# A change to a kernel

A Trainium2 kernel in Tile for eight cores. Each change is traced through the code before it is run; then its result is given, and at the end why.

## The inputs

From the reference program:

~~~python
D_MODEL = 2048
BATCH = 1
SEQ = 1024
DEPTH = 1
N_MIXERS = 2
EPS = 1e-6
CONV_WIDTH = 3
CONV_DIM = D_MODEL
GLA_HEADS = 4
GLA_KEY_DIM = D_MODEL // 2
GLA_VAL_DIM = D_MODEL
GLA_HEAD_K = GLA_KEY_DIM // GLA_HEADS
GLA_HEAD_V = GLA_VAL_DIM // GLA_HEADS
GLA_GATE_RANK = 16
GATE_LOGIT_NORMALIZER = 16.0
GLA_CHUNK = 64
GLA_IN_DIM = 2 * GLA_KEY_DIM + 2 * GLA_VAL_DIM + GLA_GATE_RANK
kernel_name = "hybrid_shortconv_gla_interleaved"
_drawn_inputs = setup_float32
def setup_float32(seed: int = 0) -> dict:
    key = jax.random.key(0)
    ks = jax.random.split(key, 16)
    nrm = lambda k, shape, s: jax.random.normal(k, shape, jnp.float32) * s
    return {
        "x": nrm(ks[0], (BATCH, SEQ, D_MODEL), 1.0),
        "norm0_w": 1.0 + nrm(ks[1], (D_MODEL,), 0.02),
        "conv0_w_in": nrm(ks[2], (D_MODEL, 4 * CONV_DIM), D_MODEL ** -0.5),
        "conv0_w_conv": nrm(ks[3], (CONV_DIM, CONV_WIDTH), CONV_WIDTH ** -0.5),
        "conv0_w_out": nrm(ks[4], (CONV_DIM, D_MODEL), CONV_DIM ** -0.5),
        "norm1_w": 1.0 + nrm(ks[5], (D_MODEL,), 0.02),
        "gla1_w_in": nrm(ks[6], (D_MODEL, GLA_IN_DIM), D_MODEL ** -0.5),
        "gla1_w_gk2": nrm(ks[7], (GLA_GATE_RANK, GLA_KEY_DIM), GLA_GATE_RANK ** -0.5),
        "gla1_b_gk2": nrm(ks[8], (GLA_KEY_DIM,), 0.01),
        "gla1_gn_w": 1.0 + nrm(ks[9], (GLA_HEAD_V,), 0.02),
        "gla1_w_out": nrm(ks[10], (GLA_VAL_DIM, D_MODEL), GLA_VAL_DIM ** -0.5),
        "norm_f_w": 1.0 + nrm(ks[11], (D_MODEL,), 0.02),
    }
def setup_float32(seed=0):
    import zlib
    import numpy as np
    out = dict(_drawn_inputs(seed))
    spreads = {}
    factors = {}
    for name, (base, spread) in spreads.items():
        noise = np.random.default_rng([zlib.crc32(name.encode()), seed]).standard_normal(out[name].shape)
        drawn = base * np.exp(spread * noise) if base else spread * noise
        out[name] = __import__('jax').numpy.asarray(drawn.astype(out[name].dtype))
    for name, factor in factors.items():
        out[name] = (out[name] * factor).astype(out[name].dtype)
    return out
def setup_inputs():
    return {k: jnp.asarray(v).astype(jnp.bfloat16) for k, v in setup_float32(0).items()}
~~~

## The kernel

This version passes the check below.

~~~python
import concourse.bass as bass
from concourse import mybir
from concourse.masks import make_identity
from concourse.libnrt import (
    PhysicalAddress,
    get_dma_mask_from_physical,
    logical_to_physical_core_id,
)
F32 = mybir.dt.float32
BF16 = mybir.dt.bfloat16
ACT = mybir.ActivationFunctionType
ALU = mybir.AluOpType
AX = mybir.AxisListType
ENG = mybir.EngineType
R = 8
T = 1024
D = 2048
P = 128
KT = D // P
HT = 512
QT = 256
CW = D // R
PARTS = (1, 1, 1, 1, 1, 1, 1, 2)
EPS = 1e-6
RG = [list(range(8))]
ORDER = (1, 2, 3, 0)
K_OUTER = 12
def input_shard_spec():
    eight = ("core_a", "core_b", "hbm")
    return {"conv0_w_out": (None, eight), "conv0_w_conv": (eight, None)}
def kernel(tc, ins, outs):
    nc = tc.nc
    with tc.manual_schedule(engines={ENG.PE, ENG.DVE, ENG.Activation, ENG.Pool, ENG.SP}):
        _body(tc, nc, ins, outs)
def _body(tc, nc, ins, outs):
    x = ins["x"][0]
    w_in = ins["conv0_w_in"]
    w_out = ins["conv0_w_out"]
    w_conv = ins["conv0_w_conv"]
    n0 = ins["norm0_w"]
    nf = ins["norm_f_w"]
    out = outs[0][0]
    pid = nc.gpsimd.partition_id()
    with (
        tc.sbuf_pool(name="big", bufs=1) as big,
        tc.sbuf_pool(name="wk", bufs=2) as wk,
        tc.sbuf_pool(name="wo", bufs=3) as wob,
        tc.psum_pool(name="ps", bufs=8) as ps,
    ):
        n0_t = wob.tile([1, D], BF16, name="ob")
        n0_f = big.tile([P, KT], F32, name="n0_f")
        wc_t = big.tile([P, 2, 3], BF16, name="wc_t")
        wc_f = big.tile([P, 2, 3], F32, name="wc_f")
        nf_b = big.tile([P, CW], BF16, name="nf_b")
        xT = [big.tile([P, KT, HT], BF16, name=f"xT{h}") for h in range(2)]
        wt = big.tile([P, KT, 4, CW], BF16, name="wt")
        wo = big.tile([P, KT, CW], BF16, name="wo")
        x_own = big.tile([P, T // P, CW], BF16, name="x_own")
        ones = big.tile([P, P], F32, name="ones")
        ident = big.tile([P, P], BF16, name="ident")
        warm = wk.tile([P, HT], BF16, name="warm")
        diag = big.tile([P, P], F32, name="diag")
        r_own = big.tile([P, P], F32, name="r_own")
        xo = wob.tile([P, D], BF16, name="ob")
        one = big.tile([1, 1], BF16, name="one")
        eps_t = big.tile([P, 1], F32, name="eps_t")
        tiny = big.tile([P, 1], F32, name="tiny")
        mhalf = big.tile([P, 1], F32, name="mhalf")
        PIECES = {"A": (0, HT, (0, 1)), "B1": (HT, QT, (0, 1)), "B2a": (HT + QT, QT, (0,)), "B2b": (HT + QT, P, (1,)), "B2c": (HT + QT + P, P, (1,))}
        y = {n: big.tile([P, len(c), t], BF16, name=f"y{n}") for n, (_, t, c) in PIECES.items()}
        ya = {n: big.tile([P, R, len(c), t], BF16, name=f"ya{n}") for n, (_, t, c) in PIECES.items()}
        NT = T // P
        fin = [big.tile([P, R, n, CW // n + 2], BF16, name=f"fin{t}") for t, n in enumerate(PARTS)]
        cu = [big.tile([P, 2 + T], F32, name=f"cu{c}") for c in range(2)]
        r_b = big.tile([P, R, P], F32, name="r_b")
        r2_b = big.tile([P, T], F32, name="r2_b")
        r_f = r_b[:].rearrange("p r f -> p (r f)")
        def new():
            return ps.tile([P, HT], F32, name="mm")
        nc.vector.memset(warm[:], 0.0)
        nc.vector.memset(one[:], 1.0)
        nc.vector.memset(eps_t[:], EPS)
        nc.vector.memset(mhalf[:], -0.5)
        nc.vector.memset(ones[:], 1.0)
        for c in range(2):
            nc.vector.memset(cu[c][:, 0:2], 0.0)
        w_g = w_in.rearrange("k (g c) -> k g c", g=4)
        def load_w(eng, p, j):
            eng.dma_start(
                out=wt[:, j, :, :], in_=w_g[j * P : (j + 1) * P, :, bass.ds(p * CW, CW)]
            )
        def load_x(h, k, n):
            nc.sync.dma_start_transpose(
                out=xT[h][:, k : k + n, :], in_=x[h * HT : (h + 1) * HT, k * P : (k + n) * P]
            )
        nc.sync.dma_start(out=n0_t[:], in_=n0[:].unsqueeze(0))
        pid_act = nc.scalar.partition_id()
        for gs in (slice(1, 3), slice(0, 4, 3)):
            nc.scalar.dma_start(
                out=wt[:, 0, gs, :], in_=w_g[0:P, gs, bass.ds(pid_act * CW, CW)]
            )
        load_w(nc.scalar, pid_act, 2)
        load_x(0, 0, 1)
        load_x(0, 1, 1)
        for k in range(2, KT, 2):
            load_x(0, k, 2)
        for q in range(0, KT, 4):
            load_x(1, q, 4)
        load_w(nc.gpsimd, pid, 1)
        load_w(nc.gpsimd, pid, 3)
        for j in range(4, KT):
            load_w(nc.gpsimd, pid, j)
            if j == 7:
                nc.gpsimd.dma_start(out=xo[:], in_=x[bass.ds(pid * P, P), :])
        make_identity(nc, ident[:])
        with nc.allow_non_contiguous_dma(reason="small"):
            nc.gpsimd.dma_start(out=wc_t[:], in_=w_conv.rearrange("(c p) w -> p c w", p=P))
        pw = new()
        def warm_up(n):
            for _ in range(n):
                nc.tensor.matmul(pw[:], lhsT=warm[:, 0:P], rhs=warm[:], start=True, stop=True)
        warm_up(6)
        pn = new()
        for k in range(KT):
            nc.tensor.matmul(
                pn[:, k : k + 1], lhsT=n0_t[:, k * P : (k + 1) * P], rhs=one[:], start=True, stop=True
            )
        warm_up(2)
        nc.vector.tensor_copy(n0_f[:], pn[:, 0:KT])
        def scale_w(j):
            nc.vector.tensor_scalar(
                out=wt[:, j, :, :], in0=wt[:, j, :, :], scalar1=n0_f[:, j : j + 1],
                scalar2=None, op0=ALU.mult,
            )
        def own_rstd():
            sq = [wk.tile([P, 1], F32, name=n) for n in ("s1", "s2")]
            s3 = wk.tile([P, 1], F32, name="s3")
            for i in range(2):
                junk = wk.tile([P, HT], F32, name="zr")
                nc.scalar.activation(
                    junk[:].bitcast(BF16), xo[:, i * (D // 2) : (i + 1) * (D // 2)], ACT.Square,
                    accum_out=sq[i][:],
                )
            return sq, s3
        def mm_in(pt, g, c, t0, tn, ks):
            h, o = t0 // HT, t0 % HT
            for k in ks:
                nc.tensor.matmul(
                    pt[:, 0:tn], lhsT=wt[:, k, g, c * P : (c + 1) * P], rhs=xT[h][:, k, o : o + tn],
                    start=(k == 0), stop=(k == KT - 1),
                )
        class Mix:
            def __init__(self, c, t0, tn, dst):
                self.c, self.t0, self.tn, self.dst = c, t0, tn, dst
                self.rs, self.r2s = r_f[:, t0 : t0 + tn], r2_b[:, t0 : t0 + tn]
            def tmp(self, n):
                return wk.tile([P, HT], F32, name=n)[:, 0 : self.tn]
            def cc(self, p):
                self.cr = self.tmp("cr")
                nc.vector.tensor_tensor(self.cr, p[:, 0 : self.tn], self.r2s, op=ALU.mult)
            def u(self, p):
                v0, self.v1 = self.tmp("v0"), self.tmp("v1")
                c, tn, o = self.c, self.tn, 2 + self.t0
                v1 = self.v1
                nc.vector.tensor_tensor(cu[c][:, o : o + tn], p[:, 0:tn], self.cr, op=ALU.mult)
                nc.scalar.activation(v0, cu[c][:, o - 2 : o - 2 + tn], ACT.Copy, scale=wc_f[:, c, 0:1])
                nc.vector.scalar_tensor_tensor(
                    v1, cu[c][:, o - 1 : o - 1 + tn], wc_f[:, c, 1:2], v0, op0=ALU.mult, op1=ALU.add
                )
                nc.vector.scalar_tensor_tensor(
                    v1, cu[c][:, o : o + tn], wc_f[:, c, 2:3], v1, op0=ALU.mult, op1=ALU.add
                )
                nc.vector.tensor_tensor(v1, v1, self.rs, op=ALU.mult)
            def z(self, p):
                zr = self.tmp("zr")
                nc.vector.tensor_tensor(zr, p[:, 0 : self.tn], self.rs, op=ALU.mult)
                nc.scalar.activation(zr, zr, ACT.Silu)
                nc.vector.tensor_tensor(self.v1, zr, self.v1, op=ALU.mult)
            def b(self, p):
                for d, lo, n in self.dst:
                    nc.vector.tensor_tensor(
                        d, p[:, lo : lo + n], self.v1[:, lo : lo + n], op=ALU.mult
                    )
            def step(self, g, p):
                (self.b, self.cc, self.u, self.z)[g](p)
            def gates(self, gs):
                for g in gs:
                    p = new()
                    mm_in(p, g, self.c, self.t0, self.tn, range(KT))
                    self.step(g, p)
        def lhs_y(tt, k):
            r, c = k // 2, k % 2
            if tt < 4:
                return ya["A"][:, r, c, tt * P : (tt + 1) * P]
            if tt < 6:
                return ya["B1"][:, r, c, (tt - 4) * P : (tt - 3) * P]
            if c:
                return ya["B2b" if tt == 6 else "B2c"][:, r, 0, :]
            return ya["B2a"][:, r, 0, (tt - 6) * P : (tt - 5) * P]
        def mm_out(po, tt, ks, first, last, lo=0, n=CW):
            for i, k in enumerate(ks):
                nc.tensor.matmul(
                    po[:, 0:n], lhsT=lhs_y(tt, k), rhs=wo[:, k, lo : lo + n],
                    start=(first and i == 0), stop=(last and i == len(ks) - 1),
                )
        def pre_norm(po, tt, i, added):
            w = CW // PARTS[tt]
            s = fin[tt][:, 0, i, :]
            if added:
                rs = po[:, 0:w]
            else:
                rs = wk.tile([P, CW], F32, name="rs")[:, 0:w]
                nc.vector.tensor_tensor(rs, po[:, 0:w], x_own[:, tt, i * w : (i + 1) * w], op=ALU.add)
            junk = wk.tile([P, CW], BF16, name="junk")
            with nc.allow_low_precision(reason="one rounding of the finished partial sum"):
                nc.scalar.activation(junk[:, 0:w], rs, ACT.Square, accum_out=s[:, w : w + 1])
            nc.vector.tensor_tensor(s[:, 0:w], rs, nf_b[:, i * w : (i + 1) * w], op=ALU.mult)
        def finish(tt):
            f = fin[tt]
            w = CW // PARTS[tt]
            s1, s2, s3 = (wk.tile([P, 1], F32, name=n) for n in ("s1", "s2", "s3"))
            nc.vector.tensor_reduce(
                s1[:], f[:, :, :, w : w + 1].rearrange("p r n o -> p (r n) o"), axis=AX.XY, op=ALU.add
            )
            nc.scalar.activation(s2[:], s1[:], ACT.Sqrt, scale=1.0 / D, bias=eps_t[:])
            nc.vector.reciprocal(s3[:], s2[:])
            ob = wob.tile([P, R, CW], BF16, name="ob")
            o_v = out[tt * P : (tt + 1) * P, :].rearrange("p (r c) -> p r c", r=R)
            n = 4 if tt == 7 else 1
            parts = [slice(i * R // n, (i + 1) * R // n) for i in range(n)]
            for h in parts:
                nc.vector.tensor_scalar(
                    ob[:, h, :].rearrange("p r (n c) -> p (r n) c", n=PARTS[tt]),
                    f[:, h, :, 0:w].rearrange("p r n c -> p (r n) c"),
                    s3[:], None, op0=ALU.mult,
                )
            for arm in tc.SwitchCoreId([ENG.SP], 128):
                if arm.logical % R == 0:
                    for h in parts:
                        nc.sync.dma_start(out=o_v[:, h, :], in_=ob[:, h, :])
        for gs in (slice(1, 3), slice(0, 4, 3)):
            nc.vector.tensor_scalar(
                out=wt[:, 0, gs, :], in0=wt[:, 0, gs, :], scalar1=n0_f[:, 0:1], scalar2=None, op0=ALU.mult
            )
        for k in range(1, 9):
            scale_w(k)
        sq, s3 = own_rstd()
        nc.vector.tensor_scalar(s3[:], sq[0][:], sq[1][:], 1.0 / D, op0=ALU.add, op1=ALU.mult)
        nc.vector.tensor_scalar(s3[:], s3[:], EPS, None, op0=ALU.add)
        nc.gpsimd.tensor_tensor(s3[:], s3[:], mhalf[:], op=ALU.pow)
        nc.vector.tensor_scalar(diag[:], ident[:], s3[:], None, op0=ALU.mult)
        for k in range(9, KT):
            scale_w(k)
        nc.vector.tensor_copy(wc_f[:], wc_t[:])
        pt = {(g, c): new() for g in ORDER for c in range(2) if (g, c) != (0, 1)}
        for k in range(K_OUTER):
            for (g, c), t in pt.items():
                mm_in(t, g, c, 0, HT, [k])
            if k == 9:
                pr = new()
                nc.tensor.matmul(pr[:, 0:P], lhsT=ones[:], rhs=diag[:], start=True, stop=True)
                nc.scalar.activation(r_own[:], pr[:, 0:P], ACT.Copy)
                with tc.collective(replica_groups=RG, shared_outs=[r_b[:]], sems=1) as cc:
                    inc = cc.remote_dma_broadcast_einops(
                        r_b[:], r_own[:], remote_sem=cc.sems[0], repeat="R p f -> S p R f"
                    )
                    cc.wait_inc(cc.sems[0], inc, acquire=[r_b[:]])
                for h in range(2):
                    s = slice(h * HT, (h + 1) * HT)
                    nc.scalar.activation(r2_b[:, s], r_f[:, s], ACT.Square)
        for f in fin:
            nc.gpsimd.memset(f[:].rearrange("p r n c -> p (r n c)").bitcast(F32), 0.0)
        nc.gpsimd.dma_start(out=wo[:], in_=w_out.rearrange("(k p) c -> p k c", p=P))
        nc.gpsimd.dma_start(
            out=x_own[:], in_=x[:, bass.ds(pid * CW, CW)].rearrange("(t p) c -> p t c", p=P)
        )
        nc.gpsimd.dma_start(
            out=nf_b[:], in_=nf[bass.ds(pid * CW, CW)].unsqueeze(0).to_broadcast([P, CW])
        )
        with tc.collective(
            replica_groups=RG,
            shared_outs=[t[:] for t in ya.values()] + [t[:] for t in fin],
            sems=len(PIECES) + NT,
        ) as cc:
            sem_y = dict(zip(PIECES, cc.sems))
            sem_f = cc.sems[len(PIECES) :]
            def gather_y(*names):
                inc = [
                    cc.remote_dma_broadcast_einops(
                        ya[n][:], y[n][:], remote_sem=sem_y[n], repeat="R p c t -> S p R c t"
                    )
                    for n in names
                ]
                for n, i in zip(names, inc):
                    cc.wait_inc(sem_y[n], i, acquire=[ya[n][:]])
            def gather_f(tts):
                for arm in tc.SwitchCoreId([ENG.Pool]):
                    me = arm.logical % R
                    phys = [
                        logical_to_physical_core_id(arm.logical - me + q, arm.node_id_4, trn_type="TRN2")
                        for q in range(R)
                    ]
                    masks = [get_dma_mask_from_physical(q, phys[0]) for q in phys]
                    pa = PhysicalAddress.from_phys(phys[0])
                    for tt in tts:
                        if me == 0:
                            cc.wait_inc(
                                sem_f[tt], PARTS[tt] * sum(m.bit_count() for m in masks[1:]),
                                acquire=[fin[tt][:, 1:R, :, :]],
                            )
                        else:
                            w = CW // PARTS[tt] + 1
                            for i in range(PARTS[tt]):
                                cc.remote_dma(
                                    fin[tt][:, me, i, 0:w], fin[tt][:, 0, i, 0:w],
                                    remote_sem=sem_f[tt], pid=pa.pnc, routing_id=pa.rid,
                                    dma_engine_mask=masks[me],
                                )
            def out_tile(tt):
                po = new()
                mm_out(po, tt, range(KT), True, True)
                pre_norm(po, tt, 0, False)
            for g, c in sorted(pt, key=lambda gc: gc[1]):
                mm_in(pt[g, c], g, c, 0, HT, range(K_OUTER, KT))
            m = Mix(0, 0, HT, [(y["A"][:, 0, :], 0, HT)])
            for g in ORDER:
                m.step(g, pt[g, 0])
            m = Mix(1, 0, HT, [(y["A"][:, 1, :], 0, HT)])
            for g in ORDER[:3]:
                m.step(g, pt[g, 1])
            m.gates([0])
            gather_y("A")
            m = Mix(0, HT, HT, [(y["B1"][:, 0, :], 0, QT), (y["B2a"][:, 0, :], QT, QT)])
            m.gates(ORDER)
            gather_y("B2a")
            m = Mix(1, HT, QT, [(y["B1"][:, 1, :], 0, QT)])
            m.gates(ORDER)
            gather_y("B1")
            for tt in range(5):
                out_tile(tt)
                gather_f([tt])
                if tt >= 2:
                    finish(tt - 2)
            m = Mix(1, HT + QT, QT, [(y["B2b"][:, 0, :], 0, P), (y["B2c"][:, 0, :], P, P)])
            m.gates(ORDER[:2])
            nc.scalar.activation(tiny[:], eps_t[:], ACT.Silu)
            m.gates(ORDER[2:3])
            nc.scalar.activation(tiny[:], eps_t[:], ACT.Sqrt)
            m.gates(ORDER[3:])
            gather_y("B2b", "B2c")
            finish(3)
            out_tile(5)
            gather_f([5])
            finish(4)
            for tt in (6, 7):
                w = CW // PARTS[tt]
                for i in range(PARTS[tt]):
                    po = new()
                    nc.tensor.matmul(
                        po[:, 0:w], lhsT=ident[:], rhs=x_own[:, tt, i * w : (i + 1) * w],
                        start=True, stop=False,
                    )
                    mm_out(po, tt, range(0, KT, 2), False, False, i * w, w)
                    mm_out(po, tt, range(1, KT, 2), False, True, i * w, w)
                    pre_norm(po, tt, i, True)
                if tt == 6:
                    finish(5)
            gather_f([6, 7])
            finish(6)
            finish(7)
~~~

## The check

Each version is built for the chip and then run in the instruction-level simulator with its race detector on. The run must end, and the outputs must be finite and agree with the reference within bounds. A version can fail by a data race, a semaphore race, a deadlock, NaN or inf, wrong values, a read of memory that it has not written, or a refusal by the build. The simulator fills memory that was never written with NaN and refuses most reads of bytes that still belong to an earlier tile. Tile gives a tile its slot at its first write; tiles of one tag take their slots in the order in which the code first writes them, while other ready work may be reordered; a deadlock over slots is found when the kernel is built.

## Change 1, to the kernel above

~~~diff
--- before.py
+++ after.py
@@ -67,9 +67,10 @@
         tiny = big.tile([P, 1], F32, name="tiny")
         mhalf = big.tile([P, 1], F32, name="mhalf")
         PIECES = {"A": (0, HT, (0, 1)), "B1": (HT, QT, (0, 1)), "B2a": (HT + QT, QT, (0,)), "B2b": (HT + QT, P, (1,)), "B2c": (HT + QT + P, P, (1,))}
+        NT = T // P
         y = {n: big.tile([P, len(c), t], BF16, name=f"y{n}") for n, (_, t, c) in PIECES.items()}
         ya = {n: big.tile([P, R, len(c), t], BF16, name=f"ya{n}") for n, (_, t, c) in PIECES.items()}
-        NT = T // P
+        snd = big.tile([P, CW // 2 + 2], BF16, name="snd")
         fin = [big.tile([P, R, n, CW // n + 2], BF16, name=f"fin{t}") for t, n in enumerate(PARTS)]
         cu = [big.tile([P, 2 + T], F32, name=f"cu{c}") for c in range(2)]
         r_b = big.tile([P, R, P], F32, name="r_b")
@@ -99,7 +100,6 @@
             nc.scalar.dma_start(
                 out=wt[:, 0, gs, :], in_=w_g[0:P, gs, bass.ds(pid_act * CW, CW)]
             )
-        load_w(nc.scalar, pid_act, 2)
         load_x(0, 0, 1)
         load_x(0, 1, 1)
         for k in range(2, KT, 2):
@@ -107,25 +107,24 @@
         for q in range(0, KT, 4):
             load_x(1, q, 4)
         load_w(nc.gpsimd, pid, 1)
-        load_w(nc.gpsimd, pid, 3)
-        for j in range(4, KT):
+        make_identity(nc, ident[:])
+        for j in range(2, KT):
             load_w(nc.gpsimd, pid, j)
             if j == 7:
                 nc.gpsimd.dma_start(out=xo[:], in_=x[bass.ds(pid * P, P), :])
-        make_identity(nc, ident[:])
         with nc.allow_non_contiguous_dma(reason="small"):
             nc.gpsimd.dma_start(out=wc_t[:], in_=w_conv.rearrange("(c p) w -> p c w", p=P))
         pw = new()
         def warm_up(n):
             for _ in range(n):
                 nc.tensor.matmul(pw[:], lhsT=warm[:, 0:P], rhs=warm[:], start=True, stop=True)
-        warm_up(6)
+        warm_up(4)
         pn = new()
         for k in range(KT):
             nc.tensor.matmul(
                 pn[:, k : k + 1], lhsT=n0_t[:, k * P : (k + 1) * P], rhs=one[:], start=True, stop=True
             )
-        warm_up(2)
+        warm_up(4)
         nc.vector.tensor_copy(n0_f[:], pn[:, 0:KT])
         def scale_w(j):
             nc.vector.tensor_scalar(
@@ -205,7 +204,7 @@
                 )
         def pre_norm(po, tt, i, added):
             w = CW // PARTS[tt]
-            s = fin[tt][:, 0, i, :]
+            s = snd[:] if i else fin[tt][:, 0, 0, :]
             if added:
                 rs = po[:, 0:w]
             else:
@@ -215,7 +214,7 @@
             with nc.allow_low_precision(reason="one rounding of the finished partial sum"):
                 nc.scalar.activation(junk[:, 0:w], rs, ACT.Square, accum_out=s[:, w : w + 1])
             nc.vector.tensor_tensor(s[:, 0:w], rs, nf_b[:, i * w : (i + 1) * w], op=ALU.mult)
-        def finish(tt):
+        def finish(tt, on_act=False):
             f = fin[tt]
             w = CW // PARTS[tt]
             s1, s2, s3 = (wk.tile([P, 1], F32, name=n) for n in ("s1", "s2", "s3"))
@@ -229,11 +228,12 @@
             n = 4 if tt == 7 else 1
             parts = [slice(i * R // n, (i + 1) * R // n) for i in range(n)]
             for h in parts:
-                nc.vector.tensor_scalar(
-                    ob[:, h, :].rearrange("p r (n c) -> p (r n) c", n=PARTS[tt]),
-                    f[:, h, :, 0:w].rearrange("p r n c -> p (r n) c"),
-                    s3[:], None, op0=ALU.mult,
-                )
+                dst = ob[:, h, :].rearrange("p r (n c) -> p (r n) c", n=PARTS[tt])
+                src = f[:, h, :, 0:w].rearrange("p r n c -> p (r n) c")
+                if on_act:
+                    nc.scalar.activation(dst, src, ACT.Copy, scale=s3[:])
+                else:
+                    nc.vector.tensor_scalar(dst, src, s3[:], None, op0=ALU.mult)
             for arm in tc.SwitchCoreId([ENG.SP], 128):
                 if arm.logical % R == 0:
                     for h in parts:
@@ -280,10 +280,11 @@
         with tc.collective(
             replica_groups=RG,
             shared_outs=[t[:] for t in ya.values()] + [t[:] for t in fin],
-            sems=len(PIECES) + NT,
+            sems=len(PIECES) + NT + 1,
         ) as cc:
             sem_y = dict(zip(PIECES, cc.sems))
-            sem_f = cc.sems[len(PIECES) :]
+            sem_f = cc.sems[len(PIECES) : -1]
+            sem_l = cc.sems[-1]
             def gather_y(*names):
                 inc = [
                     cc.remote_dma_broadcast_einops(
@@ -293,7 +294,7 @@
                 ]
                 for n, i in zip(names, inc):
                     cc.wait_inc(sem_y[n], i, acquire=[ya[n][:]])
-            def gather_f(tts):
+            def arms():
                 for arm in tc.SwitchCoreId([ENG.Pool]):
                     me = arm.logical % R
                     phys = [
@@ -301,21 +302,24 @@
                         for q in range(R)
                     ]
                     masks = [get_dma_mask_from_physical(q, phys[0]) for q in phys]
-                    pa = PhysicalAddress.from_phys(phys[0])
-                    for tt in tts:
-                        if me == 0:
-                            cc.wait_inc(
-                                sem_f[tt], PARTS[tt] * sum(m.bit_count() for m in masks[1:]),
-                                acquire=[fin[tt][:, 1:R, :, :]],
-                            )
-                        else:
-                            w = CW // PARTS[tt] + 1
-                            for i in range(PARTS[tt]):
-                                cc.remote_dma(
-                                    fin[tt][:, me, i, 0:w], fin[tt][:, 0, i, 0:w],
-                                    remote_sem=sem_f[tt], pid=pa.pnc, routing_id=pa.rid,
-                                    dma_engine_mask=masks[me],
-                                )
+                    yield me, PhysicalAddress.from_phys(phys[0]), masks
+            def send(tt, me, pa, masks):
+                if me:
+                    w = CW // PARTS[tt] + 1
+                    cc.remote_dma(
+                        fin[tt][:, me, 0, 0:w], fin[tt][:, 0, 0, 0:w], remote_sem=sem_f[tt],
+                        pid=pa.pnc, routing_id=pa.rid, dma_engine_mask=masks[me],
+                    )
+            def receive(tt, me, pa, masks):
+                if me == 0:
+                    cc.wait_inc(
+                        sem_f[tt], sum(m.bit_count() for m in masks[1:]),
+                        acquire=[fin[tt][:, 1:R, 0, :]],
+                    )
+            def gather_f(tt):
+                for where in arms():
+                    send(tt, *where)
+                    receive(tt, *where)
             def out_tile(tt):
                 po = new()
                 mm_out(po, tt, range(KT), True, True)
@@ -336,35 +340,46 @@
             m = Mix(1, HT, QT, [(y["B1"][:, 1, :], 0, QT)])
             m.gates(ORDER)
             gather_y("B1")
-            for tt in range(5):
+            for tt in range(6):
                 out_tile(tt)
-                gather_f([tt])
+                gather_f(tt)
                 if tt >= 2:
-                    finish(tt - 2)
+                    finish(tt - 2, tt % 2 == 1)
             m = Mix(1, HT + QT, QT, [(y["B2b"][:, 0, :], 0, P), (y["B2c"][:, 0, :], P, P)])
-            m.gates(ORDER[:2])
+            m.gates(ORDER[:1])
+            finish(4)
+            m.gates(ORDER[1:2])
             nc.scalar.activation(tiny[:], eps_t[:], ACT.Silu)
             m.gates(ORDER[2:3])
             nc.scalar.activation(tiny[:], eps_t[:], ACT.Sqrt)
             m.gates(ORDER[3:])
             gather_y("B2b", "B2c")
-            finish(3)
-            out_tile(5)
-            gather_f([5])
-            finish(4)
-            for tt in (6, 7):
-                w = CW // PARTS[tt]
-                for i in range(PARTS[tt]):
-                    po = new()
-                    nc.tensor.matmul(
-                        po[:, 0:w], lhsT=ident[:], rhs=x_own[:, tt, i * w : (i + 1) * w],
-                        start=True, stop=False,
-                    )
-                    mm_out(po, tt, range(0, KT, 2), False, False, i * w, w)
-                    mm_out(po, tt, range(1, KT, 2), False, True, i * w, w)
-                    pre_norm(po, tt, i, True)
-                if tt == 6:
-                    finish(5)
-            gather_f([6, 7])
+            finish(5)
+            H = CW // 2
+            def last_even(tt, lo, n):
+                po = new()
+                nc.tensor.matmul(
+                    po[:, 0:n], lhsT=ident[:], rhs=x_own[:, tt, lo : lo + n], start=True, stop=False
+                )
+                mm_out(po, tt, range(0, KT, 2), False, False, lo, n)
+                return po
+            def last_odd(po, tt, i, lo, n):
+                mm_out(po, tt, range(1, KT, 2), False, True, lo, n)
+                pre_norm(po, tt, i, True)
+            p6 = last_even(6, 0, CW)
+            p7 = last_even(7, 0, H)
+            last_odd(p6, 6, 0, 0, CW)
+            last_odd(p7, 7, 0, 0, H)
+            for where in arms():
+                send(6, *where)
+                send(7, *where)
+            last_odd(last_even(7, H, H), 7, 1, H, H)
+            inc = cc.remote_dma_broadcast_einops(
+                fin[7][:, :, 1, 0 : H + 1], snd[:, 0 : H + 1], remote_sem=sem_l, repeat="R p f -> S p R f"
+            )
+            for where in arms():
+                receive(6, *where)
+                receive(7, *where)
+            cc.wait_inc(sem_l, inc, acquire=[fin[7][:, :, 1, :]])
             finish(6)
             finish(7)
~~~

### Trace

1. Hunks in order.
- Tiles: `NT` moves up, and `snd` [128, 130] bf16 joins `big`.
- Loads: weight row 2 moves from the ACT queue to Pool, and `make_identity` moves ahead of loads 2..15.
- PE: `warm_up` goes from 6+2 to 4+4.
- `pre_norm`: part `i=1` writes `snd` instead of `fin[7][:, 0, 1, :]`.
- `finish`: gains `on_act`, which scales with an ACT Copy.
- Collective: one more semaphore, `sem_l`.
- `gather_f`: becomes `arms`/`send`/`receive`, covering part 0 only.
- Tail: tile 5 joins the loop, the `finish` calls move, tiles 6 and 7 interleave, and part 1 of tile 7 travels by broadcast.

2. Space. `snd` needs 260 bytes per partition. The large `big` tiles are `xT` 32768, `wt` 32768, `ya` 32768, `fin` 7·4128+4160 = 33056, `cu` 8208, `wo` 8192, `r_b` and `r2_b` 8192 together, `x_own` 4096 and `y` 4096. With the small ones `big` is about 166.6 kB. `wk` is about 21.5 kB and `wob` 12.3 kB. The sum is near 200.6 kB. The Trainium skill's SBUF page gives about 208 KiB usable, 212992 bytes, so roughly 12 kB stays free.

3. Loads. Is each of the 16 rows still written before `scale_w`? Row 0 comes from ACT in two slices, row 1 from `load_w(nc.gpsimd, pid, 1)`, and rows 2..15 from `for j in range(2, KT)`. At `j == 7` the `xo` load is still issued. `pid_act` is still used for row 0. `ident` is first read by `diag`, well after its new place on Pool, and `make_identity` has no input that comes from later Pool work. Nothing is missing.

4. Warm-up. `pw` takes one slot and `pn` the next; the later four matmuls rewrite `pw`, as two did before. `warm` and `pw` are still live there. `pn` is evacuated to `n0_f` after the column matmuls. The total is still eight warm-up matmuls.

5. `pre_norm` with `s = snd[:] if i else fin[tt][:, 0, 0, :]`. For tt=0..6, `PARTS` is 1, w=256, and the fin row has 258 columns; column 256 takes the sum of squares. For tt=7, w=128: part 0 writes columns 0..127 and 128 of `fin[7][:, 0, 0]`, and part 1 writes the same columns of `snd`. `snd` is 130 wide, so column 128 exists. `snd[:, 0 : H + 1]` sends 0..128, all written; column 129 is never sent. The accumulator is still bf16 under `allow_low_precision`, as for `fin`.

6. Does `fin[7][:, 0, 1]` on core 0 lose its writer? Local compute no longer writes it. The broadcast `repeat="R p f -> S p R f"` places rank R's source in slot R of every receiver S. The gather of `ya` uses the same form, and `lhs_y` reads all eight r from it, own rank included. So slot 0 of part 1 on core 0 is filled by its own broadcast. The destination `fin[7][:, :, 1, 0 : H + 1]` is [128, 8, 129], matching p R f against a [128, 129] source. The slice is strided with row step 260 elements; dim 0 is the partition, and later steps stay inside the row of 8·2·130 elements.

7. Semaphores. `sems` is 5+8+1 = 14. `cc.sems[5:-1]` is indices 5..12, eight entries for tt 0..7, and `sem_l` is index 13. No entry is shared. `send` issues one remote DMA per sender per tile; `receive` waits for `sum(m.bit_count() for m in masks[1:])`, without the factor `PARTS[tt]`. For tt=7 the old count was 2 per sender mask, and now part 0 alone is sent on `sem_f[7]`. The count equals the increments. `sem_l` takes only the broadcast, and its `inc` goes into `cc.wait_inc(sem_l, inc, ...)` on every core. No other increment can satisfy either wait.

8. Can a remote broadcast land before a peer's memset of `fin`? Peers other than core 0 now receive into `fin[7]` too. The memsets are on Pool ahead of the collective, and `shared_outs` already lists every `fin` tile on every core. The handshake's code is not printed, but it is the one that `ya` and core 0's `fin` are declared through, and the declaration covers the new destination. The memset writes part 1 before the collective, and no local compute writes those bytes afterwards.

9. Does `receive(7)` or the broadcast touch bytes a reader holds? `send(7)` reads part 0 of slot 0; the broadcast writes part 1 of all slots. They are disjoint. The acquires are `[:, 1:R, 0, :]` and `[:, :, 1, :]`; with local slot 0 part 0 they cover all that `finish(7)` reads. On cores 1..7, slots other than 0 of part 0 keep zero from the memset, so `finish` stays finite and its result is not stored.

10. Pool order at the tail. Cores 1..7: send 6, send 7, broadcast, wait `sem_l`. Core 0: broadcast, wait 6, wait 7, wait `sem_l`. Core 0's broadcast precedes its waits, and no sender waits for that broadcast or for those waits before sending. The broadcast needs `snd`, which ACT and DVE write in `last_odd(..., 1, H, H)`, placed before every later `finish`. No cycle forms.

11. Middle order. `out_tile(5)` now runs before the B2b mix. `lhs_y(5, k)` takes `ya["B1"]` columns 128..255, acquired by `gather_y("B1")`. In the loop, tt=2 runs `finish(0)`, tt=3 `finish(1, True)`, tt=4 `finish(2)` and tt=5 `finish(3, True)`; then come 4, 5, 6 and 7. Each tile is finished once, after its `gather_f` or, for tiles 6 and 7, after its `receive`. `finish(4)` stalls DVE on core 0 until peers send tile 4, and those sends precede any peer wait on B2b or B2c.

12. ACT Copy with `scale=s3[:]`: the Trainium skill's ScalarE page allows a per-partition pointer scale, and `u` already uses Copy that way. Source and destination are [128, 8, 256] for tt=1 and 3. The table sets include copy as filler, so Sqrt is undisturbed.

13. Slots. `s1`, `s2`, `s3` have two buffers; each `finish` uses one of each and releases it. `ob` has three, reused after its store. No Mix temporary shares a tag with them; `zr` is shared only with `own_rstd`, far earlier.

14. PSUM. `p6` and `p7` are separate tiles of the eight-slot tag, so each `start=True` clears its own bank. Evens run k=0,2..30, odds 1..31, and `stop` falls on the last odd. The second half takes a third slot with `lo=128`, n=128, matching `nf_b[:, 128:256]`. Odds of tiles 6 and 7 read B2b and B2c, acquired earlier; evens read B2a columns 0..127 and 128..255.

15. Weighing. No fault was followed to a failure. The riskiest new access is the broadcast into `fin[7][:, :, 1, 0 : H + 1]` on all cores; `cc.wait_inc(sem_l, inc, acquire=[fin[7][:, :, 1, :]])` closes it. What remains open is the builder's handling of a sliced shared output. The forecast is a pass.

Verdict before the run: it passes the check (chance of passing: 85 in 100).

### Result

The version passed the check.

## Why change 1 passed

A near version read memory that it had not written, or went out of bounds:

~~~text
concourse.bass_interp.WorkerFailure: Worker process crashed during simulation: 1 (exit code 1), 2 (exit code 1), 3 (exit code 1), 4 (exit code 1), 5 (exit code 1), 6 (exit code 1), 7 (exit code 1), 8 (exit code 1)
Worker 1 raised RuntimeError: Attempt to read data for sbuf tensor snd_140 (id: 36) accessed memory that's partially uninitialized
(The other workers' errors are in this exception's `raised`, and on stderr.)
~~~

From that version to this one:

~~~diff
--- before.py
+++ after.py
@@ -376,5 +376,5 @@
             last_odd(last_even(7, H, H), 7, 1, H, H)
             inc = cc.remote_dma_broadcast_einops(
-                fin[7][:, :, 1, :], snd[:], remote_sem=sem_l, repeat="R p f -> S p R f"
+                fin[7][:, :, 1, 0 : H + 1], snd[:, 0 : H + 1], remote_sem=sem_l, repeat="R p f -> S p R f"
             )
             for where in arms():
~~~

The easiest place to break is the new send buffer. `snd` has `CW // 2 + 2` = 130 columns. `pre_norm` with `i` = 1 fills columns 0..127 with its `tensor_tensor` and column 128 through `accum_out`, while column 129 has no writer. The loop `for f in fin:` memsets every `fin` tile, so the padding column of the old part 1 slot held zero; `snd` gets no memset. The rule comes from the message and the stated check: a read of unwritten bytes can end the run.

The near version broadcast `snd[:]`, all 130 columns, and died with `sbuf tensor snd_140` "partially uninitialized". This version sends `snd[:, 0 : H + 1]`, 129 columns, all written, into `fin[7][:, :, 1, 0 : H + 1]`. `finish(7)` reads only `0:w` and `w : w + 1` with w = 128, so it does not need column 129.

The reads of the received part are ordered by `cc.wait_inc(sem_l, inc, acquire=[fin[7][:, :, 1, :]])`. It executes nothing itself, but this core's later reads of those bytes wait for the count. Tile 7's part 0 is now one send per peer, which matches the total without `PARTS[tt]`.

On a chip. No chip run of this version is shown, and a pass in the simulator leaves that open.

The trace in hindsight. The forecast was right, and step 5 decided it: columns 0..128 of `snd` are written and "column 129 is never sent".

Step 10 is false where it orders Pool as "broadcast, wait 6, wait 7, wait `sem_l`": these `cc.wait_inc` calls execute nothing and hold no engine; this core's later reads and writes of the acquired `fin` slices wait. Its "No cycle forms" still stands.

Step 8 rested on the handshake, whose code is not printed. Step 15 left the builder's handling of a sliced shared output open; the pass settles that for the checker. Step 15 also ranked the destination as riskiest, while the near version failed on the source. Step 14 is false in its ranges: `KT` is 2048 // 128 = 16, so the evens are k = 0,2..14 and the odds 1..15; the split and the buffers that it names are right. Step 2 puts `big` slightly low, since its tiles add up to about 166.8 kB. The other counts hold: 14 semaphores, row step 260, `fin` at 33056 bytes, about 200.6 kB in all.

To carry over. When a change sends from a new buffer instead of a slot that was memset, compare the columns that its writers fill with the columns that the send reads, padding included.
